# A change to a kernel

A Trainium2 kernel in raw Bass. Each change is traced through the code before it is run; then its result is given, and at the end why.

## The inputs

From the reference program:

~~~python
D_MODEL = 1024
BATCH = 1
SEQ = 256
DEPTH = 2
HEAD_DIM = 64
ATTN_Q_HEADS = 8
ATTN_KV_HEADS = 2
ATTN_GROUP = ATTN_Q_HEADS // ATTN_KV_HEADS
ATTN_WIDTH = ATTN_Q_HEADS * HEAD_DIM
ATTN_KV_WIDTH = ATTN_KV_HEADS * HEAD_DIM
WINDOW = 128
ATTN_BLOCK = 128
RWKV_HEADS = 8
RWKV_WIDTH = RWKV_HEADS * HEAD_DIM
DECAY_LORA = 64
ICLR_LORA = 64
GATE_LORA = 128
RWKV_SIZES = (RWKV_WIDTH, RWKV_WIDTH, RWKV_WIDTH, DECAY_LORA, ICLR_LORA, GATE_LORA)
RWKV_COLS = sum(RWKV_SIZES)
RWKV_LN_EPS = 64e-5
RET_HEADS = 8
RET_WIDTH = RET_HEADS * HEAD_DIM
RET_CHUNK = 128
ROPE_BASE = 10000.0
N_BRANCH = 3
IN_SIZES = (ATTN_WIDTH, ATTN_KV_WIDTH, ATTN_KV_WIDTH, RWKV_COLS,
            RET_WIDTH, RET_WIDTH, RET_WIDTH, RET_WIDTH, N_BRANCH * D_MODEL)
IN_WIDTH = sum(IN_SIZES)
D_FF = -((-8 * D_MODEL) // (3 * 256)) * 256
NORM_EPS = 1e-6
DEPTH_2 = 1
MIX_WIDTH = D_MODEL
MLSTM_WIDTH = MIX_WIDTH // 2
MLSTM_HEADS = 4
MLSTM_HEAD_DIM = MLSTM_WIDTH // MLSTM_HEADS
MLSTM_CHUNK = 128
def setup_inputs(seed=0):
    out = dict(first_inputs(seed))
    for name, value in second_inputs(seed + 1).items():
        if name != "x":
            out[name + "_2"] = value
    return out
def setup_inputs(seed=0):
    import zlib
    import numpy as np
    out = dict(_drawn_inputs(seed))
    spreads = {}
    factors = {'attn_q_norm_g': 8.0,
     'attn_k_norm_g': 8.0,
     'attn_sinks': 29.424,
     'rwkv_w2': 8.0,
     'rwkv_k_k': 7.343,
     'rwkv_k_a': 4.51,
     'rwkv_lnx_g': 4.644,
     'rwkv_lnx_b': 4.991,
     'b_ada_2': 2.696,
     'g_mix_2': 5.49,
     'conv_qk_b_2': 34.292,
     'mlstm_norm_g_2': 8.0,
     'conv_hy_b_2': 3.012,
     'hy_freq_2': 5.851,
     'hyena_norm_g_2': 8.0,
     'g_ffn_2': 5.645,
     'g_final_2': 8.007}
    for name, (base, spread) in spreads.items():
        noise = np.random.default_rng([zlib.crc32(name.encode()), seed]).standard_normal(out[name].shape)
        drawn = base * np.exp(spread * noise) if base else spread * noise
        out[name] = jnp.asarray(drawn.astype(out[name].dtype))
    for name, factor in factors.items():
        out[name] = (out[name] * factor).astype(out[name].dtype)
    return out
~~~

## The kernel

This version passes the check below. Parts that the changes do not touch are left out, as marked.

~~~python
import math
from contextlib import ExitStack
import numpy as np
import concourse.bass as bass
import concourse.mybir as mybir
from concourse.alu_op_type import AluOpType as ALU
F32 = mybir.dt.float32
U32 = mybir.dt.uint32
F32R = mybir.dt.float32r
ACT = mybir.ActivationFunctionType
AX = mybir.AxisListType.X
P = 128
T = 256
TT = T // P
D = 1024
# ... lines 16 to 18 left out
HEADS = 8
HB = HEADS * HD // P
F_FF = 2816
FB = F_FF // P
W_IN = 7680
EPS = 1e-6
# ... lines 25 to 30 stand in the diff
    0, 1, 2, 6, 10, 14, 15, 16, 20, 24, 28, 32, 36)
RW_BLOCKS = 14
H2, DH2 = 4, 128
EXPERTS, CAP, F_E = 16, 32, 2048
IN2 = 3600
RING, SLOT = 3, 4096
# ... lines 37 to 67 left out
BLOCK = 1 << BASE_LEVEL
# ... lines 69 to 75 left out
    before = sum(2 if m in TILED else 1 for m in SPLIT if m < n)
# ... lines 77 to 79 left out
C_ID, C_ONES, C_BD, C_PERM, C_DUP, C_COS, C_SIN = 0, 128, 256, 384, 512, 768, 1024
C_LVL = 1280
C_GRAM = C_LVL + (LEVELS - BASE_LEVEL) * P
C_CAUSAL = C_GRAM + 512
C_BAND = C_CAUSAL + P
# ... lines 85 to 90 left out
D_CS, D_CI, D_MASK, D_Z, D_SEL, D_IOTA, D_TOK, D_NT = 0, 1024, 2048, 3072, 3328, 3840, 4096, 4098
# ... lines 92 to 100 left out
def layer_constants():
# ... lines 102 to 117 left out
        at = C_LVL + (n - BASE_LEVEL) * P
        c[:, at:at + P] = (p // (2 * m) == f // (2 * m)) & (p // m % 2 == 0) & (f // m % 2 == 1)
    for n, keep in enumerate([p > f, p <= f, p < f, p <= f]):
# ... lines 121 to 131 left out
def second_constants():
# ... lines 133 to 149 left out
    for h in range(H2):
# ... lines 151 to 166 left out
def pack_second(a):
    rows = lambda v: np.concatenate([v, np.zeros((P - v.shape[0],) + v.shape[1:], v.dtype)], axis=0)
    b = a["b_in_2"][0]
    bias = np.concatenate([b[:2048], b[2064:]])
# ... lines 171 to 176 left out
def build(nc, io):
    ctx = ExitStack()
    with ctx:
# ... lines 180 to 196 left out
        small = sb("small", [P, 64])
        tri = sb("tri", [P, 2 * TT * HEADS * P])
        solve_tmp = sb("solve_tmp", [P, 144])
# ... lines 200 to 203 left out
        bias = sb("bias", [P, 4])
        PS = ctx.enter_context(nc.psum_tensor("PS", [P, 8, 512], F32))
        def w_(at, *dims):
            n = 1
            for d in dims:
                n *= d
            v = work[:, at:at + n]
            if len(dims) == 2:
                v = v.rearrange("p (a b) -> p a b", b=dims[1])
            if len(dims) == 3:
                v = v.rearrange("p (a b c) -> p a b c", b=dims[1], c=dims[2])
            if len(dims) == 4:
                v = v.rearrange("p (a b c d) -> p a b c d", b=dims[1], c=dims[2], d=dims[3])
            return v
# ... lines 218 to 229 left out
        ident, ones, bd = con[:, C_ID:C_ID + P], con[:, C_ONES:C_ONES + P], con[:, C_BD:C_BD + P]
        perm = con[:, C_PERM:C_PERM + P]
        epsc, lnxc, onec = bias[:, 0:1], bias[:, 1:2], bias[:, 2:3]
        X1, X2, X3 = (w_(n * 1024, HB, T) for n in range(3))
        W1S = w_(2048, HEADS, P)
        LM, Q1 = (tri[:, n * TT * HEADS * P:(n + 1) * TT * HEADS * P].rearrange("p (u s) -> p u s", s=P) for n in range(2))
        Q0 = w_(0, TT * HEADS, P)
        LP = proj[:, B_K:B_K + 4, :].rearrange("p a b -> p (a b)").rearrange("p (c i) -> p c i", i=BLOCK)
        XB = proj[:, B_LORA:B_LORA + 2, :].rearrange("p a b -> p (a b)").rearrange("p (i c) -> p i c", c=BLOCK // 2)
        KK, AT = w_(3072, HB, T), w_(4096, HB, T)
        AR = w_(5120, HB, TT, 2, P)
        GT, Y = w_(7168, HB, T), w_(8192, HB, T)
        GM = w_(9216, HEADS, 3 * P)
        SHIFT = w_(0, RW_BLOCKS, T)
        VTOK, BKT = w_(13312, TT, 512), w_(14336, 2, 512)
        RHS, U, ST = w_(2048, HEADS, HD), w_(2560, HEADS, HD), w_(15872, HB, 2, HD)
        MID, SC, MIDE = small[:, 0:8].rearrange("p (a b) -> p a b", b=TT), small[:, 8:12], small[:, 12:16]
        MX, MM, SK, SUM = small[:, 16:24], small[:, 24:32], small[:, 32:40], small[:, 40:48]
        ATS, SCO, PT = w_(0, 5, T), w_(9216, 1024), w_(10240, HEADS, P)
        KDUP, VATT = w_(1280, 2, T), w_(1792, TT, P)
        DEC, SM = tri[:, 0:HEADS * 3 * P].rearrange("p (h s) -> p h s", s=3 * P), w_(3072, HEADS, 3 * P)
        ROT = w_(12288, HB, T)
        GATED = w_(6144, HB, T)
        VRET, XR = w_(14336, TT, 512), w_(14336, HB, T)
        SQ, STD, RSTD = w_(5120, KD, T), w_(0, T), w_(256, T)
# ... lines 255 to 286 left out
        mod_rows = w_(15360, 512)
# ... lines 288 to 309 left out
        layer_sems = range(z_ready.num, oc_ready.num + 1)
        assert sorted(s.num for s in L.values()) == list(layer_sems)
# ... lines 312 to 322 left out
        def hrow(h):
            return slice(HD * (h % 2), HD * (h % 2) + HD)
        def matrix(t, h):
            return HEADS * t + HEADS // 2 * (h % 2) + h // 2
        c2 = w_(12288, D_WORK)
        c3 = cond.rearrange("p k n -> p (k n)")[:, 0:D_N - D_WORK]
        p2 = w_(16384, P2_N)
# ... lines 330 to 333 left out
        MASK2 = c2[:, D_MASK:D_MASK + 1024]
        FILT, KF = w_(0, TT, 4, 512), w_(4096, TT, 2, 2, 512)
        HYW3, DELTA = w_(8192, 2048), w_(10240, 2048)
        YF = w_(10240, TT, 2, 512)
        TMP = w_(8192, 4, 512)
        WIN = proj[:, 56:60, :].rearrange("p a b -> p (a b)").rearrange("p (a b) -> p a b", b=512)
        ZTOK = WIN
# ... lines 341 to 353 stand in the diff
        XS = proj[:, 8:24, :].rearrange("p e (k s) -> p e k s", s=CAP)
        XSE = proj[:, 24, :].rearrange("p (k s) -> p k s", s=CAP)
        PICK = rounded("pick", "proj", 25 * T, [TT, 512])
        GE = proj[:, 29, :]
        flat = lambda a: proj[:, a:a + 2, :].rearrange("p a b -> p (a b)")
        HSE, HE, HTE, YE = flat(32), flat(34), flat(36), flat(38)
# ... lines 360 to 368 left out
        E2F = w_(0, 4, T)
        G_STAT = stat[:, 0:4 * TT]
        more_slots = w_(0, 4, SLOT)
# ... lines 372 to 381 left out
            return tri[:, 0:SLOT] if at == RING else more_slots[:, at - RING - 1, :]
        def place_full(m):
            return place_sems[PLACES[turn(m) % RING_E]]
        def expert_full(pair, m):
            return PLACE_BASE[PLACES[turn(m) % RING_E]] + 16 * (PAIR * EXPERT_SLOTS // RING_E * pair + turn(m) // RING_E + 1)
        def first_slot(m):
# ... lines 388 to 394 stand in the diff
            moe_sum vec2 out_done place6 place7 h2_scaled z_conv ye_last""".split()
        again = list(L.values())
# ... lines 397 to 403 stand in the diff
         moe_sum, vec2, out_done, place6, place7, h2_scaled, z_conv, ye_last) = (S[n] for n in names2)
        BASE2 = START + LAYERS * LAYER_BLOCKS
        FULL2 = 32 * LAYERS * LAYER_SLOTS // RING
        place_sems = ring_full + [place6, place7]
        PLACE_BASE = [FULL2 + 32 * 5, FULL2 + 32 * 3, FULL2 + 32 * 4] + [0] * (RING_E - RING)
# ... lines 409 to 414 left out
        def second_sync(sp, load, by_rows):
# ... lines 416 to 480 left out
            for n, last in enumerate(OUT_ENDS):
                k = slice(OUT_ENDS[n - 1] + 1 if n else 0, last + 1)
# ... lines 483 to 487 left out
        def second_tensor(pe):
            nt = nc.tensor
            def token_sums(bank, x, lo=0, hi=2, last=2):
                for t in range(TT):
                    for k in range(lo, hi):
                        mm = nt.matmul(PS[:, bank + t, 0:1], x[:, k, P * t:P * (t + 1)], ones[:, 0:1], start=(k == 0), stop=(k == last - 1))
                return mm
            def token_rows(bank):
                for t in range(TT):
                    mm = nt.transpose(PS[:, bank, T + P * t:T + P * (t + 1)], N_STAT[:, t:t + 1].broadcast_to([P, P]), ident)
                mm.then_inc(ss2, 1)
            def four_columns(bank, src, signal):
                for b in range(4):
                    for t in range(TT):
                        c = TT * b + t
                        mm = nt.matmul(PS[:, bank, c:c + 1], src[:, b, P * t:P * (t + 1)], ones[:, 0:1], start=True, stop=True)
                mm.then_inc(signal, 1)
            def four_rows(bank, n):
                pe.wait_ge(r_rs, n)
                for b in range(4):
                    for t in range(TT):
                        c, at = TT * b + t, T * (b % 2) + P * t
                        mm = nt.transpose(PS[:, bank + b // 2, at:at + P], G_STAT[:, c:c + 1].broadcast_to([P, P]), ident)
                mm.then_inc(r_wide, 1)
            def product(q, weight, moving, kn, n_blocks=2, m=P, scaled=None):
                if q >= 2:
                    if q - 2 < 16:
                        pe.wait_ge(act2, q - 1)
# ... lines 516 to 563 left out
            def mlstm():
                pe.wait_ge(act2, 8)
                pe.wait_ge(kf_out, 6)
                for t in range(TT):
                    for b in range(H2):
                        mm = nt.transpose(PS[:, 4 + t, P * b:P * (b + 1)], proj[:, 8 + b, P * t:P * (t + 1)], ident)
                mm.then_inc(m_tr, 1)
# ... lines 571 to 604 stand in the diff
                n = q - 16
                for k in range(lo, hi):
                    at = 2048 * (n % 2) + 256 * k + P * b
                    mm = nt.matmul(PS[:, OUT_BANK[n], T * b:T * (b + 1)], ring[:, out_place(n), at:at + P], hT[:, k, :],
                                   start=(k == 0), stop=(k == KD - 1))
# ... lines 610 to 625 stand in the diff
                            mm = nt.matmul(PS[:, 2 + 2 * kt + s, :], CS[:, t, s, P * kt:P * (kt + 1)], ZTOK[:, t, :], start=(t == 0), stop=(t == 1))
                        return mm
                    for kt in range(TT):
                        if kt == 1:
                            pe.wait_ge(cat_ready if o else m_h, 1 if o else H2)
                        spectrum(kt, 0)
# ... lines 632 to 652 left out
                for k in range(KD):
                    nt.matmul(PS[:, 5, 0:EXPERTS], mod[:, 24 + k:25 + k].broadcast_to([P, P]), wrt[:, k, :], start=(k == 0), stop=(k == KD - 1))
                for odd in range(2):
                    for half in range(2):
                        c = EXPERTS + 4 * odd
                        nt.matmul(PS[64 * half:64 * half + 64, 5, c:c + 4], ident[:, odd::2], mod[:, 24 + half:32:2], start=True, stop=True)
                pe.wait_ge(r_sq, 2)
                four_columns(2, E2F, r_ss)
            def out():
# ... lines 662 to 664 left out
                pe.wait_ge(act2, 16)
# ... lines 666 to 683 left out
            def route():
# ... lines 685 to 691 left out
                def turned_tokens(lo, hi):
                    for i in range(lo, hi):
                        t, g = i // 2, i % 2
                        for b in range(4):
                            mm = nt.transpose(PS[:, 4 + i, P * b:P * (b + 1)], TOKENS[:, 4 * g + b, P * t:P * (t + 1)], ident)
# ... lines 697 to 699 left out
                for t in range(TT):
                    mm = nt.transpose(PS[0:EXPERTS, 3, P * t:P * (t + 1)], LOG[:, t, :], ident)
# ... lines 702 to 707 left out
                nt.matmul(PS[:, 3, :], ones[0:EXPERTS, :], DIAG[0:EXPERTS, :], start=True, stop=True).then_inc(row_ready, 1)
                pe.wait_ge(topk_done, 2)
                for a in range(2):
                    mm = nt.matmul(PS[:, 2, EXPERTS * a:EXPERTS * (a + 1)], REP[:, a, :, :].rearrange("p a b -> p (a b)"),
                                   ident[0:EXPERTS, 0:EXPERTS], start=True, stop=True)
# ... lines 713 to 733 left out
            def turned(e):
                pe.wait_ge(he_ready, e + 1)
                for c in range(4):
                    mm = nt.transpose(PS[:, 4, P * c:P * (c + 1)], HE[:, c::4], ident)
# ... lines 738 to 760 left out
            def scatter(lo, hi):
                for b in range(lo, hi):
                    src = (YE, YE2)[b // 4]
# ... lines 764 to 837 left out
        def second_scalar(act):
            na = nc.scalar
            def root(n):
                act.wait_ge(ss2, (1, 3, 4)[n - 1])
                at = (2, 6, 2)[n - 1]
                na.activation(N_STAT, PS[:, at:at + TT, 0], ACT.Sqrt, bias=epsc, scale=1.0 / D).then_inc(std2, 1)
            def shifted():
                for k in range(KD):
                    act.wait_ge(h2_scaled, k + 1)
                    na.activation(hT[:, k, :], hT[:, k, :], ACT.Identity, bias=mod[:, k:k + 1]).then_inc(h2_ready, 1)
            def four_roots(n):
                act.wait_ge(r_ss, n)
                na.activation(G_STAT, PS[:, 2, 0:4 * TT], ACT.Sqrt, bias=epsc, scale=1.0 / P).then_inc(r_std, 1)
# ... lines 851 to 853 left out
            def proj_out(lo, hi):
                for q in range(lo, hi):
                    act.wait_ge(block_done, BASE2 + q + 1)
                    at = IN2_BLOCKS[q // 2]
                    for b in range(2):
                        if at is None:
                            n = 2 * (q % 2) + b
                            ins = na.activation(G4[0:H2, n, :], PS[0:H2, q % 2, T * b:T * (b + 1)], ACT.Identity,
                                                bias=p2[0:H2, P2_BG + n:P2_BG + n + 1])
                        else:
                            n = at + 2 * (q % 2) + b
                            ins = na.activation(proj[:, n, :], PS[:, q % 2, T * b:T * (b + 1)], ACT.Sigmoid if at == 12 else ACT.Identity,
                                                bias=p2[:, P2_BIN + n:P2_BIN + n + 1])
                    ins.then_inc(act2, 1)
            def filter_windows(lo, hi):
                for i in range(lo, hi):
# ... lines 870 to 872 left out
                    na.activation(WIN[:, i % 2, :], DELTA[:, 512 * c:512 * (c + 1)], ACT.Exp, scale=c3[:, D_NT - D_WORK + t:D_NT - D_WORK + t + 1]).then_inc(f_win, 1)
            def filter_spectra(lo, hi):
                for i in range(lo, hi):
                    o, s, kt = i // 4, i // 2 % 2, i % 2
                    act.wait_ge(kf_ready, i + 1)
                    na.activation(KF[:, kt, o, s, :], PS[:, 4 + i % 4, :], ACT.Copy).then_inc(kf_out, 1)
# ... lines 879 to 892 left out
            na.activation(LF[0:H2], LF[0:H2], ACT.Exp, scale=-1.0).then_inc(ln_rows, 1)
            act.wait_ge(ln_rows, 1)
            na.activation(LF[0:H2], LF[0:H2], ACT.Ln, bias=onec[0:H2, :]).then_inc(ln_rows, 1)
# ... lines 896 to 898 left out
            proj_out(7, 8)
            filter_spectra(4, 8)
            act.wait_ge(m_tr, 1)
            for t in range(TT):
                na.activation(VT2[:, t, :], PS[:, 4 + t, :], ACT.Copy).then_inc(m_out, 1)
            act.wait_ge(rows_ready, 2)
# ... lines 905 to 916 stand in the diff
                    act.wait_ge(z_tr, 2 * o + t + 1)
                    na.activation(ZTOK[:, t, :], PS[:, 6 + t if o else (7, 0)[t], :], ACT.Copy).then_inc(z_out, 1)
                if o == 0:
                    act.wait_ge(m_h, H2)
                    na.activation(E2F, HS2, ACT.Square).then_inc(r_sq, 1)
                    four_roots(1)
            four_roots(2)
            na.activation(LOG_SHIFT, PS[:, 5, 0:EXPERTS], ACT.Copy)
            na.activation(TOKEN_SHIFT, PS[:, 5, EXPERTS:EXPERTS + KD], ACT.Copy)
# ... lines 926 to 929 left out
            na.activation(bias[:, 3:4], onec, ACT.Exp)
            act.wait_ge(rt_max, 1)
            na.activation(LOG, LOG, ACT.Exp).then_inc(rt_exp, 1)
# ... lines 933 to 937 left out
            na.activation(IG.rearrange("p a b -> p (a b)"), PS[:, 2, 0:32], ACT.Copy).then_inc(ix_out, 1)
            for k in range(KD):
                act.wait_ge(xs_psum, k + 1)
                na.activation(XS[:, :, k, :], banks(4 + k % 4, 1, EXPERTS, CAP), ACT.Identity, bias=TOKEN_SHIFT[:, 4 * (k % 2) + k // 2:4 * (k % 2) + k // 2 + 1]).then_inc(xs_out, 1)
            with act.Fori(0, EXPERTS) as e:
# ... lines 943 to 945 left out
                na.activation(HTE, PS[:, 4, :], ACT.Copy).then_inc(ht_out, 1)
            na.activation(bias[:, 3:4], onec, ACT.Sqrt)
            for n in range(4):
                x = slice(2 * n, 2 * n + 2)
                act.wait_ge(moe_sum, n + 1)
                na.activation(SQ2[:, x, :], xT[:, x, :], ACT.Square).then_inc(sq2, 1)
                if n == 0:
                    act.wait_ge(expert_slots, EXPERT_SLOTS * (EXPERTS + 1))
                    na.activation(YE2, PS[:, 4, :], ACT.Copy).then_inc(ye_last, 1)
            root(3)
        def second_vector(dve):
            nv = nc.vector
            count = [0]
            def link(ins):
                count[0] += 1
                ins.then_inc(vec2, 1)
                dve.wait_ge(vec2, count[0])
            def add_squares(sq, n):
                x = slice(2 * n, 2 * n + 2)
# ... lines 965 to 971 left out
            def token_roots(n):
                dve.wait_ge(std2, n)
                return nv.reciprocal(N_STAT, N_STAT)
# ... lines 975 to 1002 left out
            def conv(dst, src, w, b, lo, hi, blocks):
                tap = lambda i, j: p2[:, w + blocks * j + i:w + blocks * j + i + 1]
                u = lambda i: proj[:, src + i, :]
# ... lines 1006 to 1015 left out
                if src == 0:
# ... lines 1017 to 1019 left out
            def mlstm():
                f = G4[0:H2, 1::2, :]
                i_ = G4[0:H2, 0::2, :]
                lf, bb, aa, nm, emr, zer = (a[0:H2] for a in (LF, BB, AA, NM, EMR, ZER))
                dve.wait_ge(act2, 6)
# ... lines 1025 to 1031 left out
                link(nv.tensor_tensor_scan(bb[:, 1, ::-1], zer[:, 0, :], lf[:, 1, ::-1], 0.0, ALU.add, ALU.add))
                link(nv.tensor_tensor(aa, i_, bb, ALU.subtract))
                link(nv.tensor_tensor_scan(nm[:, 0, :], zer[:, 0, :], aa[:, 0, :], NEG, ALU.add, ALU.max))
                nv.tensor_tensor_scan(nm[:, 1, ::-1], zer[:, 0, :], aa[:, 1, ::-1], NEG, ALU.add, ALU.max).then_inc(rows_ready, 1)
                dve.wait_ge(rows_ready, 1)
                link(nv.tensor_tensor(emr, bb, nm, ALU.add))
# ... lines 1038 to 1068 stand in the diff
                dve.wait_ge(r_std, n)
                nv.reciprocal(G_STAT, G_STAT).then_inc(r_rs, 1)
            def group_norm(n, x, gain, at, gate):
                dve.wait_ge(r_wide, n)
                wide = banks((4, 6)[n - 1], 2, 4, T)
                for b in range(4):
                    ins = nv.scalar_tensor_tensor(hT[:, at + b, :], x[:, b, :], p2[:, gain + b:gain + b + 1], wide[:, b, :], ALU.mult, ALU.mult)
# ... lines 1076 to 1080 left out
            def hyena():
                z = HX2[:, 8:12, :]
                dve.wait_ge(m_h, H2)
                for o in range(2):
                    for kt in range(TT):
                        dve.wait_ge(u2_ready, TT * o + kt + 1)
                        x, f = PS[:, 2 + 2 * kt:4 + 2 * kt, :], KF[:, kt, o, :, :]
                        for n, (a, b) in enumerate(((0, 0), (1, 1), (0, 1), (1, 0))):
# ... lines 1089 to 1095 left out
                    for half in range(2):
# ... lines 1097 to 1102 left out
                        nv.tensor_tensor(zh, zh, HX2[:, 4 * o + half:4 * o + 4:2, :], ALU.mult).then_inc(z_ready2, 1)
                        dve.wait_ge(z_ready2, 2 * o + half + 1)
# ... lines 1105 to 1108 left out
                    if o == 0:
                        dve.wait_ge(act2, 16)
# ... lines 1111 to 1119 left out
            def low_tokens(lo, hi):
                for i in range(lo, hi):
                    t, c = i // 2, slice(512 * (i % 2), 512 * (i % 2) + 512)
# ... lines 1123 to 1125 left out
            def route():
                m, s = ST4[:, 0:TT], ST4[:, TT:2 * TT]
                wide = lambda a: a.unsqueeze(2).broadcast_to([P, TT, EXPERTS])
# ... lines 1129 to 1134 left out
                nv.tensor_tensor(LOG, LOG, wide(m), ALU.subtract).then_inc(rt_max, 1)
# ... lines 1136 to 1138 left out
                link(nv.reciprocal(s, s))
                nv.tensor_tensor(LOG, LOG, wide(s), ALU.mult).then_inc(rt_prob, 1)
# ... lines 1141 to 1157 left out
                eye = ident[0:EXPERTS, 0:EXPERTS].unsqueeze(2).broadcast_to([EXPERTS, EXPERTS, CAP])
                nv.tensor_tensor(DIAG[0:EXPERTS, :].rearrange("p (e s) -> p e s", s=CAP), eye,
                                 IDXF.unsqueeze(1).broadcast_to([EXPERTS, EXPERTS, CAP]), ALU.mult).then_inc(diag_ready, 1)
                for a, src in enumerate((IDXF, VAL)):
                    ins = nv.tensor_copy(REP[:, a, :, :], src.unsqueeze(1).broadcast_to([EXPERTS, 4, CAP]))
# ... lines 1163 to 1229 left out
            for n, last in enumerate(OUT_ENDS):
                k = slice(OUT_ENDS[n - 1] + 1 if n else 0, last + 1)
                wide = PS[:, 4, T:2 * T].unsqueeze(1).broadcast_to([P, k.stop - k.start, T])
                nv.tensor_tensor(hT[:, k, :], hT[:, k, :], wide, ALU.mult).then_inc(h2_ready, 1)
        block = ctx.enter_context(nc.Block())
        @block.sync
        def _(sp):
            def load(slot, pieces):
                for dst, src in pieces:
                    sp.dma_start(dst, src).then_inc(ring_full[slot], 16)
# ... lines 1240 to 1279 left out
        def _(pool):
            pool.memset(bias[:, 0:1], EPS).then_inc(bias_set, 1)
            pool.memset(bias[:, 1:2], LNX_EPS).then_inc(bias_set, 1)
            pool.memset(bias[:, 2:3], 1.0).then_inc(bias_set, 1)
            for l in range(LAYERS):
# ... lines 1285 to 1290 left out
                pool.memset(w_(9216, 2048), 0.0).then_inc(gm_zero, 1)
                pool.wait_ge(block_done, done(l, N_PROJ - 1))
                pool.memset(w_(9216 + 2048, 1024), 0.0).then_inc(gm_zero, 1)
# ... lines 1294 to 1306 left out
        def _(pe):
# ... lines 1308 to 1520 left out
            def rwkv_grams(t):
# ... lines 1522 to 1529 left out
                for h in range(HEADS):
                    bk = 2 + h % 2 + 2 * (h // 2 % 2)
# ... lines 1532 to 1537 left out
            def rwkv_levels(l):
# ... lines 1539 to 1541 left out
                for lev in range(BASE_LEVEL, LEVELS):
                    last = lev == LEVELS - 1
                    for pair in range(0, GROUPS, 2):
# ... lines 1545 to 1552 left out
                        for g in (pair, pair + 1):
# ... lines 1554 to 1557 left out
                            for i in range(4):
                                bk, c = 2 + 2 * (g % 2) + i // 2, 2 * P * (i % 2)
# ... lines 1560 to 1651 left out
            def rwkv_norm_and_retention(l):
                def scores(lo, hi):
                    for i in range(lo, hi):
                        h = SCORE_HEADS[i]
                        o, b, bk = hrow(h), h // 2, 2 + h % 2 + 2 * (h // 2 % 2)
# ... lines 1657 to 1679 left out
                for h in range(HEADS):
# ... lines 1681 to 1683 left out
                    bk, c = 2 + b // 2, T * (b % 2)
# ... lines 1685 to 1694 left out
            def mix(l, br, lo, hi):
                src, at, ready = ((proj, B_AQ, oa_out), (Y, 0, ob_ready), (proj, B_RQ, oc_ready))[br]
# ... lines 1697 to 1787 left out
        def _(act):
# ... lines 1789 to 1798 left out
            def high_weights(l, *slots):
                for n in slots:
# ... lines 1801 to 1806 left out
                    na.activation(high(n)[:, w], ring[:, n % RING, w], ACT.Copy).then_inc(high_ready, 1)
# ... lines 1808 to 1822 left out
            def norm_root(m):
                act.wait_ge(ss_ready, m + 1)
                na.activation(STD, PS[:, 2, 0:T], ACT.Sqrt, bias=epsc, scale=1.0 / D).then_inc(std_ready, 1)
# ... lines 1826 to 1829 left out
            def lora_outputs():
                for n, (dst, col) in enumerate(((X1, PL_W0), (AT, PL_A0))):
                    act.wait_ge(lora_done, n + 1)
                    for b in range(HB):
                        na.activation(dst[:, b, :], PS[:, 2 + 2 * n + b // 2, T * (b % 2):T * (b % 2 + 1)], ACT.Sigmoid,
                                      bias=par[:, col + b:col + b + 1]).then_inc(lora_out, 1)
                act.wait_ge(lora_done, 3)
                for n in range(2):
                    na.activation(GT[:, 2 * n:2 * n + 2, :].rearrange("p a b -> p (a b)"), PS[:, 6 + n, :], ACT.Copy).then_inc(lora_out, 1)
            def rwkv_prep():
# ... lines 1840 to 1842 left out
                for t in range(TT):
                    na.activation(VTOK[:, t, :], PS[:, 4 + t, :], ACT.Copy).then_inc(tok_out, 1)
            def rwkv_exponentials():
                act.wait_ge(cum_ready, 2)
                na.activation(X1[:, :, :], X1[:, :, :], ACT.Exp, scale=-KAPPA).then_inc(exps_ready, 1)
                na.activation(X3[:, :, :], X2[:, :, :], ACT.Exp, scale=-KAPPA).then_inc(exps_ready, 1)
                act.wait_ge(exps_ready, 2)
                na.activation(X2[:, :, :], X2[:, :, :], ACT.Exp, scale=KAPPA).then_inc(exps_ready, 1)
                na.activation(MIDE, MID[:, :, 1], ACT.Exp, scale=-KAPPA).then_inc(exps_ready, 1)
            def rwkv_decayed():
                act.wait_ge(tok_ready, 2)
                for n in range(2):
                    na.activation(BKT[:, n, :], PS[:, 6 + n, :], ACT.Copy).then_inc(tok_out, 1)
            def rwkv_blocks_transposed(t):
                act.wait_ge(tq_ready, t + 1)
                for n in range(2):
                    g = 2 * t + n
                    na.activation(Q0[:, 4 * g:4 * g + 4, :].rearrange("p a b -> p (a b)"), PS[:, 6 + n, :], ACT.Copy).then_inc(q0_ready, 1)
            def rwkv_chunk(t):
# ... lines 1862 to 1864 left out
                for odd in range(2):
                    na.activation(RHS[:, odd::2, :], banks(6 + odd, 1, HB, HD), ACT.Copy).then_inc(rhs_out, 1)
                act.wait_ge(u_ready, t + 1)
                na.activation(U[:, :, :].rearrange("p a b -> p (a b)"), PS[:, 2, :], ACT.Copy).then_inc(u_out, 1)
                act.wait_ge(y_ready, t + 1)
                na.activation(Y[:, :, P * t:P * (t + 1)], banks(3, 1, HB, P), ACT.Copy).then_inc(y_out, 1)
            def rwkv_norm():
                act.wait_ge(vr_ready, 1)
                for t in range(TT):
                    na.activation(VRET[:, t, :], PS[:, t, :], ACT.Copy).then_inc(vr_out, 1)
                act.wait_ge(ln_ss, 2)
                na.activation(LN_STAT, PS[:, 6, 0:4 * HB], ACT.Sqrt, bias=lnxc, scale=1.0 / HD).then_inc(ln_std, 1)
            def attention(l):
                act.wait_ge(att_ss, 1)
                na.activation(ATT_STAT, PS[:, 2, 0:4 * (HB + 1)], ACT.Sqrt, bias=epsc, scale=1.0 / HD).then_inc(att_std, 1)
                act.wait_ge(att_tr, 1)
                na.activation(VATT[:, :, :].rearrange("p a b -> p (a b)"), PS[:, 6, 0:T], ACT.Copy).then_inc(att_kv, 1)
# ... lines 1882 to 1884 left out
                na.activation(KDUP[:, :, :].rearrange("p a b -> p (a b)"), PS[:, 5, :], ACT.Copy).then_inc(att_kv, 1)
                proj_out(l, 21, 22)
                tile_highs(l, 24)
                for r, (t, heads) in enumerate(ROUNDS):
                    act.wait_ge(sc_max, r + 1)
                    na.activation(SCO, SCO, ACT.Exp).then_inc(sc_exp, 1)
                    na.activation(SK[:, 0:len(heads)], SK[:, 0:len(heads)], ACT.Exp).then_inc(sc_exp, 1)
# ... lines 1892 to 1896 left out
                    na.activation(PT[:, :, :].rearrange("p a b -> p (a b)"), banks(6, 2), ACT.Copy).then_inc(pt_out, 1)
# ... lines 1898 to 1900 left out
                    na.activation(proj[:, B_AQ + b0:B_AQ + b1, P * t:P * (t + 1)],
                                  PS[:, 4, P * b0:P * b1].rearrange("p (a b) -> p a b", b=P), ACT.Copy).then_inc(oa_out, 1)
            def retention():
                act.wait_ge(oc_psum, 1)
                na.activation(proj[:, B_RQ:B_RQ + HB, :].rearrange("p a b -> p (a b)"), banks(2, 2), ACT.Copy).then_inc(oc_out, 1)
                act.wait_ge(oc_ss, 1)
                na.activation(OC_STAT, PS[:, 2, 0:4 * HB], ACT.Sqrt, bias=epsc, scale=1.0 / HD).then_inc(oc_std, 1)
# ... lines 1908 to 1928 left out
            for lo, hi in FIRST_COLUMNS:
# ... lines 1930 to 1932 left out
                na.activation(first_columns(high_0, lo, hi), first_columns(ring[:, 0, :], lo, hi), ACT.Copy).then_inc(high_ready, 1)
# ... lines 1934 to 2004 left out
        def _(dve):
            nv = nc.vector
            count = [0]
            def link(ins):
                count[0] += 1
                ins.then_inc(vec_order, 1)
                dve.wait_ge(vec_order, count[0])
# ... lines 2012 to 2048 left out
            def norm_scale(m):
                dve.wait_ge(std_ready, m + 1)
                nv.reciprocal(RSTD, STD).then_inc(rstd_ready, 1)
# ... lines 2052 to 2078 left out
            def rwkv_prep(l):
# ... lines 2080 to 2095 left out
                nv.tensor_tensor(x2c, x2c, mid.unsqueeze(2).broadcast_to([P, 8, P]), ALU.subtract).then_inc(cum_ready, 1)
# ... lines 2097 to 2121 left out
            def rwkv_triangles(t):
                mask = con[:, C_GRAM:C_GRAM + P].bitcast(U32).unsqueeze(1).broadcast_to([P, 4, P])
                dve.wait_ge(lm_zero, 1)
                dve.wait_ge(l_ready, t + 1)
                for n in range(2):
                    nv.copy_predicated(LM[:, HEADS * t + 4 * n:HEADS * t + 4 * n + 4, :], mask, banks(4 + 2 * t + n, 1, 4, P)).then_inc(l_taken, 1)
            def diagonal_blocks(lo, hi):
                dve.wait_ge(l_taken, GROUPS)
                for n in range(lo, hi):
                    c = slice(BLOCK * n, BLOCK * (n + 1))
                    src = LM[c, :, c].rearrange("p u c -> p c u").unsqueeze(2).broadcast_to([BLOCK, BLOCK, 2, TT * HEADS])
# ... lines 2133 to 2153 left out
            def rwkv_grams(t):
# ... lines 2155 to 2158 left out
                mask = con[:, C_GRAM + P:C_GRAM + 4 * P].bitcast(U32)
                for h in range(HEADS):
# ... lines 2161 to 2163 left out
                    nv.copy_predicated(GM[:, h, :], mask, PS[:, 2 + h % 2 + 2 * (h // 2 % 2), 0:3 * P]).then_inc(gram_taken, 1)
# ... lines 2165 to 2212 left out
            def attention(l):
# ... lines 2214 to 2246 left out
                for rnd, (t, heads) in enumerate(ROUNDS):
                    n, w = len(heads), P * (t + 1)
                    s = SCO.rearrange("p (a b) -> p a b", b=w)
                    wide = lambda a: a[:, 0:n].unsqueeze(2).broadcast_to([P, n, w])
                    mask = con[:, C_BAND:C_BAND + w] if t else con[:, C_CAUSAL:C_CAUSAL + P]
# ... lines 2252 to 2268 left out
                    nv.tensor_tensor(s, s, wide(SUM), ALU.mult).then_inc(p_ready, 1)
# ... lines 2270 to 2281 left out
            def rwkv_norm_and_retention(l):
                def scores(lo, hi):
# ... lines 2284 to 2477 left out
~~~

## The check

Each version is built for the chip and then run in the instruction-level simulator with its race detector on. The run must end, and the outputs must be finite and agree with the reference within bounds. A version can fail by a data race, a semaphore race, a deadlock, NaN or inf, wrong values, a read of memory that it has not written, or a refusal by the build. The simulator fills memory that was never written with NaN and refuses most reads of bytes that still belong to an earlier tile.

## Change 1, to the kernel above

~~~diff
--- before.py
+++ after.py
@@ -25,6 +25,7 @@
 LNX_EPS = 64e-5
 KAPPA = math.exp(-0.5)
 NEG = -1e30
+BIG = 3e38
 QKV, RW, RET0, GATE0 = 0, 768, 2560, 4608
 IN_ORDER = [512, 1024, 1536, 2048, 0] + list(range(2560, W_IN, 512))
 B_AK, B_AV, B_R, B_K, B_V, B_LORA, B_GD, B_AQ, B_RQ, B_RK, B_RV, B_RG, B_GATE = (
@@ -341,13 +342,16 @@
         YT_BANK = [6, 0, 7, 1]
         OUT_BANK = [3, 1, 0, 1]
         OUT_ENDS = [3, 5, 7]
-        E2, EMS, NUM = w_(0, 2, TT, T), w_(1024, 2, T), w_(1536, 2, T)
+        E2, SMASK, NUM = w_(0, 2, TT, T), w_(1024, 2, 2, P), w_(1536, 2, T)
+        ON_DIAGONAL, OFF_DIAGONAL = slice(0, 4, 3), slice(1, 7, 5)
         HS2 = w_(2048, H2, T)
         LF, BB = (tri[:, n * 512:(n + 1) * 512].rearrange("p (a b) -> p a b", b=T) for n in range(2))
         VT2 = proj[:, 48:52, :].rearrange("p a b -> p (a b)").rearrange("p (a b) -> p a b", b=512)
         G4 = proj[:, 52:56, :]
         AA, NM, EMR, ZER = (proj[:, b:b + 2, :] for b in (0, 2, 4, 6))
-        ACOL = small[:, 0:16].rearrange("p (d t h) -> p d t h", t=TT, h=H2)
+        COLS = solve_tmp[:, 0:32]
+        ACOL, ECOL = (COLS[:, c:c + 16].rearrange("p (d t h) -> p d t h", t=TT, h=H2) for c in (0, 16))
+        RCOL = solve_tmp[:, 32:36]
         gs1, gs2 = small[:, 16:24], small[:, 24:32]
         QK2, HX2 = proj[:, 28:36, :], proj[:, 36:48, :]
         tok_high, tok_low = rounded("tok_high", "proj", 0, [TT, D]), rounded("tok_low", "proj", 49 * T, [TT, D])
@@ -388,7 +392,7 @@
             return m + 1 if m < EXTRA else m
         names2 = """two_loaded f_hid f_arg f_sin f_abs f_win f_h f_filt f_sum kf_ready kf_out
             sq2 ss2 std2 h2_ready act2 dve2 conv_ready conv_act gate_rows ln_rows rows_ready em_rows
-            m_tr m_out m_s m_em m_emo m_arg m_exp m_w m_num m_h
+            m_tr m_out m_s m_em m_den m_rs m_exp m_w m_num m_h
             z_tr z_out u2_ready yf_ready yt_ready z_ready2 r_sq r_ss r_std r_rs r_wide cat_ready
             tok2 tok2_out tok2_low rt_logit rt_max rt_exp rt_prob rt_tr topk_done ix_ready ix_out diag_ready row_ready pick_ready xs_psum xs_out
             expert_slots xs_staged ge_ready hs_ready he_ready ht_ready ht_out ye_ready scattered
@@ -397,7 +401,7 @@
         S = {n: again[i - 1] if 0 < i <= len(again) else sem(n) for i, n in enumerate(names2)}
         (two_loaded, f_hid, f_arg, f_sin, f_abs, f_win, f_h, f_filt, f_sum, kf_ready, kf_out,
          sq2, ss2, std2, h2_ready, act2, dve2, conv_ready, conv_act, gate_rows, ln_rows, rows_ready, em_rows,
-         m_tr, m_out, m_s, m_em, m_emo, m_arg, m_exp, m_w, m_num, m_h,
+         m_tr, m_out, m_s, m_em, m_den, m_rs, m_exp, m_w, m_num, m_h,
          z_tr, z_out, u2_ready, yf_ready, yt_ready, z_ready2, r_sq, r_ss, r_std, r_rs, r_wide, cat_ready,
          tok2, tok2_out, tok2_low, rt_logit, rt_max, rt_exp, rt_prob, rt_tr, topk_done, ix_ready, ix_out, diag_ready, row_ready, pick_ready, xs_psum, xs_out,
          expert_slots, xs_staged, ge_ready, hs_ready, he_ready, ht_ready, ht_out, ye_ready, scattered,
@@ -571,34 +575,59 @@
                 project(8, 9)
                 pe.wait_ge(m_out, 2)
                 pe.wait_ge(rows_ready, 2)
-                for d in range(2):
-                    for t in range(TT):
-                        at = 4 * (2 * d + t)
-                        mm = nt.transpose(PS[:, 5, at:at + 4], AA[0:H2, d, P * t:P * (t + 1)], ident[0:H2, 0:H2])
+                for n, src in enumerate((AA, EMR)):
+                    if n:
+                        pe.wait_ge(em_rows, 1)
+                    for d in range(2):
+                        for t in range(TT):
+                            at = 16 * n + 4 * (2 * d + t)
+                            mm = nt.transpose(PS[:, 5, at:at + 4], src[0:H2, d, P * t:P * (t + 1)], ident[0:H2, 0:H2])
                 mm.then_inc(m_tr, 1)
-                pe.wait_ge(em_rows, 1)
                 pe.wait_ge(conv_act, 1)
                 pe.wait_ge(kf_out, 8)
                 for h in range(H2):
                     if h:
-                        pe.wait_ge(m_h, h)
+                        pe.wait_ge(m_exp, h)
                     sel = c2[0:H2, D_SEL + P * h:D_SEL + P * (h + 1)]
-                    nt.matmul(PS[:, 3, :], sel, NM[0:H2, :, :].rearrange("p a b -> p (a b)"), start=True, stop=True)
-                    nt.matmul(PS[:, 4, :], sel, EMR[0:H2, :, :].rearrange("p a b -> p (a b)"), start=True, stop=True).then_inc(m_em, 1)
+                    nt.matmul(PS[:, 3, :], sel, NM[0:H2, :, :].rearrange("p a b -> p (a b)"), start=True, stop=True).then_inc(m_em, 1)
                     for j in range(TT):
                         mm = nt.matmul(PS[:, 2, T * j:T * (j + 1)], QK2[:, 4 + h, P * j:P * (j + 1)], QK2[:, h, :], start=True, stop=True)
                     mm.then_inc(m_s, 1)
                     project(9 + 2 * h, 10 + 2 * h)
                     pe.wait_ge(m_w, h + 1)
+                    if h:
+                        pe.wait_ge(m_h, h)
                     for d in range(2):
-                        for j in range(TT):
-                            nt.matmul(PS[:, 5, T * d:T * (d + 1)], VT2[:, j, P * h:P * (h + 1)], E2[:, d, j, :], start=(j == 0), stop=(j == 1))
+                        for t in range(TT):
+                            c, reach = TT * d + t, range(t, TT) if d else range(t + 1)
+                            for j in reach:
+                                mm = nt.matmul(PS[:, 4, c:c + 1], E2[:, d, j, P * t:P * (t + 1)], ones[:, 0:1],
+                                               start=(j == reach[0]), stop=(j == reach[-1]))
+                    mm.then_inc(m_den, 1)
                     for d in range(2):
-                        for j in range(TT):
-                            mm = nt.matmul(PS[:, 6, T * d:T * (d + 1)], ones, E2[:, d, j, :], start=(j == 0), stop=(j == 1))
-                    mm.then_inc(m_num, 1)
+                        far, near = (1, 0) if d else (0, 1)
+                        nt.matmul(PS[:, 5, T * d:T * (d + 1)], VT2[:, far, P * h:P * (h + 1)], E2[:, d, far, :], start=True, stop=False)
+                        mm = nt.matmul(PS[:, 5, T * d + P * near:T * d + P * (near + 1)], VT2[:, near, P * h:P * (h + 1)],
+                                       E2[:, d, near, P * near:P * (near + 1)], start=False, stop=True)
                     if h < H2 - 1:
                         project(10 + 2 * h, 11 + 2 * h)
+                    else:
+                        z_turned(0)
+                    pe.wait_ge(m_rs, h + 1)
+                    for c in range(4):
+                        mm = nt.transpose(PS[:, 6, P * c:P * (c + 1)], RCOL[:, c:c + 1].broadcast_to([P, P]), ident)
+                    mm.then_inc(m_num, 1)
+            def z_turned(o):
+                if o == 0:
+                    pe.wait_ge(z_conv, 1)
+                    pe.wait_ge(act2, 15)
+                for t in range(TT):
+                    for i, b in enumerate((0, 2, 1, 3)):
+                        if o and t == 0 and i % 2 == 0:
+                            pe.wait_ge(z_ready2, i // 2 + 1)
+                        bk = 6 + t if o else (7, 0)[t]
+                        mm = nt.transpose(PS[:, bk, P * b:P * (b + 1)], HX2[:, 8 + b, P * t:P * (t + 1)], ident)
+                    mm.then_inc(z_tr, 1)
             def out_loaded(n):
                 pe.wait_ge(ring_full[out_place(n)], out_full(n))
             def out_part(q, b, lo, hi):
@@ -610,16 +639,8 @@
                 return mm
             def hyena():
                 for o in range(2):
-                    if o == 0:
-                        pe.wait_ge(z_conv, 1)
-                        pe.wait_ge(act2, 15)
-                    for t in range(TT):
-                        for i, b in enumerate((0, 2, 1, 3)):
-                            if o and t == 0 and i % 2 == 0:
-                                pe.wait_ge(z_ready2, i // 2 + 1)
-                            bk = 6 + t if o else (7, 0)[t]
-                            mm = nt.transpose(PS[:, bk, P * b:P * (b + 1)], HX2[:, 8 + b, P * t:P * (t + 1)], ident)
-                        mm.then_inc(z_tr, 1)
+                    if o:
+                        z_turned(1)
                     def spectrum(kt, t):
                         pe.wait_ge(z_out, 2 * o + t + 1)
                         for s in range(2):
@@ -905,12 +926,15 @@
             na.activation(EMR[0:H2], EMR[0:H2], ACT.Exp, scale=-1.0).then_inc(em_rows, 1)
             proj_out(8, 9)
             act.wait_ge(m_tr, 2)
-            na.activation(small[:, 0:16], PS[:, 5, 0:16], ACT.Copy).then_inc(m_out, 1)
+            na.activation(COLS, PS[:, 5, 0:32], ACT.Copy).then_inc(m_out, 1)
+            act.wait_ge(m_out, 3)
             for h in range(H2):
                 act.wait_ge(m_em, h + 1)
-                na.activation(EMS.rearrange("p a b -> p (a b)"), PS[:, 4, :], ACT.Copy).then_inc(m_emo, 1)
-                act.wait_ge(m_arg, h + 1)
-                na.activation(E2, E2, ACT.Exp).then_inc(m_exp, 1)
+                for d in range(2):
+                    for j in range(TT):
+                        lo, hi = (0, P * (j + 1)) if d else (P * j, T)
+                        ins = na.activation(E2[:, d, j, lo:hi], PS[:, 3, T * d + lo:T * d + hi], ACT.Exp, bias=ACOL[:, d, j, h:h + 1])
+                ins.then_inc(m_exp, 1)
                 proj_out(9 + 2 * h, min(11 + 2 * h, 16))
             for o in range(2):
                 for t in range(TT):
@@ -1038,31 +1062,31 @@
                 nv.tensor_scalar(nm, nm, -1.0, None, ALU.mult).then_inc(rows_ready, 1)
                 dve.wait_ge(rows_ready, 2)
                 dve.wait_ge(m_out, 3)
-                e1 = E2.rearrange("p d j t -> p (d j t)")
+                e_diagonal, mask = (x.rearrange("p d (q s) -> p d q s", s=P)[:, :, ON_DIAGONAL, :]
+                                    for x in (E2.rearrange("p d j t -> p d (j t)"), MASK2.rearrange("p (d n) -> p d n", d=2)))
+                e_beside = E2.rearrange("p d j t -> p (d j t)").rearrange("p (q s) -> p q s", s=P)[:, OFF_DIAGONAL, :]
+                scores = PS[:, 2, :].rearrange("p (q s) -> p q s", s=P)
+                rcol, wide = RCOL.rearrange("p (d t) -> p d t", t=TT), PS[:, 6, :]
                 for h in range(H2):
-                    dve.wait_ge(m_em, h + 1)
-                    for d in range(2):
-                        for j in range(TT):
-                            ins = nv.tensor_scalar(E2[:, d, j, :], PS[:, 3, T * d:T * (d + 1)], ACOL[:, d, j, h:h + 1], 0.0, ALU.add, ALU.min)
-                    ins.then_inc(m_arg, 1)
+                    dve.wait_ge(m_s, h + 1)
+                    link(nv.scalar_tensor_tensor(SMASK, scores[:, ON_DIAGONAL, :].unsqueeze(1).broadcast_to([P, 2, 2, P]), DH2 ** -0.5, mask,
+                                                 ALU.mult, ALU.mult))
                     dve.wait_ge(m_exp, h + 1)
-                    link(nv.tensor_tensor(e1, e1, MASK2, ALU.mult))
-                    dve.wait_ge(m_s, h + 1)
-                    e3 = E2.rearrange("p d j t -> p d (j t)")
-                    nv.scalar_tensor_tensor(e3, PS[:, 2, :].unsqueeze(1).broadcast_to([P, 2, 512]), DH2 ** -0.5, e3, ALU.mult, ALU.mult)\
-                        .then_inc(m_w, 1)
+                    nv.scalar_tensor_tensor(e_diagonal, e_diagonal, BIG, SMASK, ALU.min, ALU.mult)
+                    nv.scalar_tensor_tensor(e_beside, scores[:, 1:3, :], DH2 ** -0.5, e_beside, ALU.mult, ALU.mult).then_inc(m_w, 1)
                     lo, hi = max(4 * h - 2, 0), min(4 * h + 2, 12)
                     dve.wait_ge(act2, 8 + hi // 2)
                     conv(HX2, 16, P2_CHW, P2_CHB, lo, hi, 12)
                     if h == H2 - 1:
                         dve.sem_inc(z_conv, 1)
+                    dve.wait_ge(m_den, h + 1)
+                    den = PS[:, 4, 0:4].rearrange("p (d t) -> p d t", t=TT)
+                    link(nv.scalar_tensor_tensor(rcol, den, -1.0, ECOL[:, :, :, h], ALU.mult, ALU.max))
+                    link(nv.tensor_tensor(rcol, den, rcol, ALU.max))
+                    nv.reciprocal(rcol, rcol).then_inc(m_rs, 1)
                     dve.wait_ge(m_num, h + 1)
-                    dve.wait_ge(m_emo, h + 1)
-                    ems = EMS.rearrange("p a b -> p (a b)")
                     num = NUM.rearrange("p a b -> p (a b)")
-                    link(nv.scalar_tensor_tensor(num, PS[:, 6, :], -1.0, ems, ALU.mult, ALU.max))
-                    link(nv.tensor_tensor(num, PS[:, 6, :], num, ALU.max))
-                    link(nv.reciprocal(num, num))
+                    link(nv.tensor_copy(num, wide))
                     link(nv.tensor_tensor(num, PS[:, 5, :], num, ALU.mult))
                     nv.tensor_tensor(HS2[:, h, :], NUM[:, 0, :], NUM[:, 1, :], ALU.add).then_inc(m_h, 1)
             def group_roots(n):
~~~

### Trace

1. The hunks in order.
   - `BIG = 3e38` is a new immediate.
   - Views: `EMS` becomes `SMASK`, work columns 1024..1535. `COLS` takes `solve_tmp` 0..31 (`ACOL` 0..15, `ECOL` 16..31) and `RCOL` takes 32..35. Two block slices are added.
   - Semaphores: `m_emo`, `m_arg` are renamed `m_den`, `m_rs` in both lists at the same positions.
   - PE: `EMR` is transposed into bank 5. The denominator goes to bank 4 as columns, the numerator to bank 5 over causal blocks, and reciprocals are turned into bank 6. `z_turned(0)` moves inside head 3.
   - ACT: one copy of 32 columns, then four Exp per head, with bias, straight from bank 3.
   - DVE: mask product, clamp, two weight products, column reciprocal, and a copy of bank 6.

2. Space and views. `E2` holds 2·2·256 = 1024 columns, `SMASK` 512 at 1024, `NUM` 512 at 1536, `HS2` from 2048. Nothing overlaps. `solve_tmp` has 144 columns and 36 are used. Its earlier users are in left-out lines. `FILT` covered columns 0..4095, and PE waits `kf_out` 8 before head 0, ahead of `m_em` 1 and `m_s` 1, so the filter matmuls have read it first.

3. Are the blocks right? Per direction, q = 2j + t-half. `slice(0, 4, 3)` gives q 0 and 3, the diagonal. Over eight blocks `slice(1, 7, 5)` gives 1 and 6: d=0 (j0,t1) and d=1 (j1,t0). `scores[:, 1:3, :]` gives (j0,t1), (j1,t0), in the same order.

4. Which parts of `E2` are written? ACT gives d=0 j=0 0..256, d=0 j=1 128..256, d=1 j=0 0..128, d=1 j=1 0..256. The denominator for d=0 reads j in `range(t + 1)` and for d=1 `range(t, TT)`: exactly those blocks. The numerator for d=0 uses j=0 over 256 columns, then j=1 over 128..255. For d=1 it uses j=1 over all, then j=0 over 0..127. No stale block is read.

5. Bank 5 flags. The first matmul of d=0 has `start=True`, clears the bits and sets columns 0..255. The near one, with `start=False`, adds on 128..255. The d=1 start clears the whole bank's bits, but d=0 is complete by then and data stays. Near for d=1 adds on 256..383, whose bits are set. Columns 0..127 never see `stop=True`. The PSUM page of the Trainium skill says `last_mm` has no observable effect, so the read is sound on the chip.
   Bank 4 has four one-column groups, each finished before the next start, so clearing does no harm.

6. Column layout. Transposes go to 16n + 4(2d+t) + h. `ACOL` and `ECOL`, rearranged "(d t h)" from 0 and 16, match. The second source waits `em_rows` 1. ACT increments it before `proj_out(8, 9)` and before its `m_tr` 2 wait, so there is no cycle. The copy raises `m_out` to 3; ACT waits for that itself before the bias pointer, and DVE waits 3 too.

7. Exp without the old clamp at 0: can inf spread? `NM` is the negated running maximum, so off-diagonal allowed pairs give arguments ≤ 0. Only masked pairs inside a diagonal block can be positive. `ALU.min` with 3e38 turns inf finite, and the zero in `SMASK` makes it 0. Valid diagonal entries are ≤ 1 and keep their value times score·scale.

8. Semaphores for `E2`, heads 0, 1, 3. ACT writes head h after `m_em` h+1, raised by the `NM` matmul. PE issued that after all reads of head h-1, and the TensorE page has matmuls completing in program order. DVE's writes of head h-1 precede `m_w` h, which PE awaited.
   Bank 3 is rewritten after `m_exp` h = 1 for head 1 and 3 for head 3. Bank 2 is rewritten after `m_w` h. Bank 4 is next written after `m_rs` h, already awaited in the preceding trip. Banks 5 and 6 follow `m_h` h. `RCOL` is rewritten after DVE waited `m_num` h, so the transposes have read it.

9. Deadlock in the loop?
   - Head 0: PE raises `m_em` and `m_s`, projects block 9, and waits `m_w` 1. DVE needs `m_s` 1 and `m_exp` 1, both available. DVE conv waits `act2` 9 (block 8), already evacuated. `m_den` 1 comes without DVE beyond `m_w`. Then `m_rs` 1, transposes, `m_num` 1, `m_h` 1.
   - Head 1: conv waits 11. ACT's `proj_out(9, 11)` needs block 10, projected in head 0 before the `m_rs` wait.
   - Head 2: conv waits 13, and block 12 is projected in head 1.
   - Head 3: conv waits 14. `z_turned(0)` waits `z_conv` 1, issued by DVE before its `m_den` 4 wait, and `act2` 15, supplied by ACT's `proj_out(13, 15)` in head 2, whose block 14 PE projects in head 2. Both arrive.

10. `z_turned(0)` banks. Bank 0 last held block 14, evacuated at `act2` 15. Bank 7 held filter spectra, evacuated at `kf_out` 8. ACT copies banks 7 and 0 while PE transposes into bank 6: different banks. `ZTOK` is proj 56..59, apart from `VT2` 48..51 and `G4`. The function's `def` follows `mlstm`, but the name is resolved on the call. Hyena's first spectra write banks 2 and 3 after `m_w` 4, which implies `m_exp` 4. Banks 4 and 5 wait `m_h` 4.

11. DVE arithmetic. `link` fences SMASK before the clamp. The two in-place products touch disjoint blocks and the last raises `m_w`; queue order is strict FIFO. `rcol` = max(-den, e^-m), then max(den, ·), then reciprocal, linked between. Each op has one PSUM input; bank 6 is copied to SBUF before the product with bank 5. Transposing `RCOL[:, c]` broadcast gives value[t] on every partition at P·c, c = 2d+t, the layout of `NUM`.

12. Operand ranks. The `SMASK` and `e_diagonal` instructions carry free dims [2, 2, 128] with offsets 0, 384, 512, 896, which do not merge: three free dims plus an immediate in `scalar_tensor_tensor`. Is that encodable? The DVE operand page says the three-pattern 3-D form `s3s3d3_tt` has no immediates. It does not give the layout of this instruction, and the printed passing lines use at most two free dims there. This stays open as a build risk.

13. Weighing. Values, fences and waits close. The riskiest new access is ACT's Exp into `E2`, closed by `m_em` h+1 behind PE's in-order reads. The unresolved item is the three-dim pattern of step 12, which would be a build refusal if the form allows only two. The forecast is a pass, with that reserve.

Verdict before the run: it passes the check (chance of passing: 64 in 100).

### Result

The version was refused by the build.

~~~text
AssertionError: scalar_tensor_tensor: in0 lowers to [[4096, 128], [0, 2], [384, 2], [1, 128]], which has 3 free dimensions of more than one element; the compiler back end takes at most two besides the partition dimension (contiguous dimensions merge: slice or rearrange the operand so that they do, or issue one scalar_tensor_tensor per outer index) (the compiler back end: "ScalarTensorTensor instruction requires 2D or 3D inputs")
  line 2028, in build: @block.vector
  line 2472, in _: second_vector(dve)
  line 1243, in second_vector: mlstm()
  line 1072, in mlstm: link(nv.scalar_tensor_tensor(SMASK, scores[:, ON_DIAGONAL, :].unsqueeze(1).broadcast_to([P, 2, 2, P]), DH2 ** -0.5, mask,
~~~

## Trying a fix

Step 12 found this. The message's `[0, 2], [384, 2], [1, 128]` are direction, `ON_DIAGONAL` block and column of `scores`, against a limit of two free dimensions. The `e_diagonal` product has the same rank. Both need one instruction per direction, which keeps every operand's values.

~~~diff
--- before.py
+++ after.py
@@ -1070,8 +1070,10 @@
                 for h in range(H2):
                     dve.wait_ge(m_s, h + 1)
-                    link(nv.scalar_tensor_tensor(SMASK, scores[:, ON_DIAGONAL, :].unsqueeze(1).broadcast_to([P, 2, 2, P]), DH2 ** -0.5, mask,
-                                                 ALU.mult, ALU.mult))
+                    for d in range(2):
+                        link(nv.scalar_tensor_tensor(SMASK[:, d, :, :], scores[:, ON_DIAGONAL, :], DH2 ** -0.5, mask[:, d, :, :],
+                                                     ALU.mult, ALU.mult))
                     dve.wait_ge(m_exp, h + 1)
-                    nv.scalar_tensor_tensor(e_diagonal, e_diagonal, BIG, SMASK, ALU.min, ALU.mult)
+                    for d in range(2):
+                        nv.scalar_tensor_tensor(e_diagonal[:, d, :, :], e_diagonal[:, d, :, :], BIG, SMASK[:, d, :, :], ALU.min, ALU.mult)
                     nv.scalar_tensor_tensor(e_beside, scores[:, 1:3, :], DH2 ** -0.5, e_beside, ALU.mult, ALU.mult).then_inc(m_w, 1)
                     lo, hi = max(4 * h - 2, 0), min(4 * h + 2, 12)
~~~

With the direction fixed, `scores`, `mask` and `e_diagonal` keep two free dimensions each, and the `SMASK` block merges to one. `e_beside` already has two. `link` counts the extra instruction itself, and `m_w` still rises once, after the last weight product. The open risk is what the refusal hid: the partial accumulation in bank 5, whose columns 0..127 never see a stop, and the waits that moved around it. The trace closed those on the chip's rules, so a pass is likelier. Chance of passing: 77 in 100.

The patched version produced NaN or inf.

~~~text
NonfiniteError: dt.float32@PS_set+1536:[[4096, 128], [1, 256]]_acted has 2002 nonfinite elements, 6.109619140625%
~~~

### A second try, on top of the first

The rank fault is gone and a fault it hid shows. `PS_set+1536` is bank 3, and `[1, 256]` fits only ACT's Exp for d = 0, j = 0. Its result has 2002 nonfinite values of 128 · 256 = 32768. Pairs with a later key, 8128 in the first diagonal block, can exceed the running maximum in `NM`; their argument is positive and Exp overflows. The old `ALU.min` with 0.0 bounded the argument; change 1's `BIG` bounds the result, after the failing instruction. Step 7 missed that. The four diagonal blocks need the clamp before Exp, and the two others, never positive, can still come straight from bank 3. DVE supplies the clamp; ACT must wait for it, also because both read bank 3. `m_rs` can carry this, twice per head.

~~~diff
--- before.py
+++ after.py
@@ -614,5 +614,5 @@
                     else:
                         z_turned(0)
-                    pe.wait_ge(m_rs, h + 1)
+                    pe.wait_ge(m_rs, 2 * h + 2)
                     for c in range(4):
                         mm = nt.transpose(PS[:, 6, P * c:P * (c + 1)], RCOL[:, c:c + 1].broadcast_to([P, P]), ident)
@@ -931,8 +931,11 @@
             for h in range(H2):
                 act.wait_ge(m_em, h + 1)
+                act.wait_ge(m_rs, 2 * h + 1)
                 for d in range(2):
+                    lo, hi = P * (1 - d), P * (2 - d)
+                    na.activation(E2[:, d, d, lo:hi], PS[:, 3, T * d + lo:T * d + hi], ACT.Exp, bias=ACOL[:, d, d, h:h + 1])
                     for j in range(TT):
-                        lo, hi = (0, P * (j + 1)) if d else (P * j, T)
-                        ins = na.activation(E2[:, d, j, lo:hi], PS[:, 3, T * d + lo:T * d + hi], ACT.Exp, bias=ACOL[:, d, j, h:h + 1])
+                        own = E2[:, d, j, P * j:P * (j + 1)]
+                        ins = na.activation(own, own, ACT.Exp)
                 ins.then_inc(m_exp, 1)
                 proj_out(9 + 2 * h, min(11 + 2 * h, 16))
@@ -1069,4 +1072,10 @@
                 rcol, wide = RCOL.rearrange("p (d t) -> p d t", t=TT), PS[:, 6, :]
                 for h in range(H2):
+                    dve.wait_ge(m_em, h + 1)
+                    for d in range(2):
+                        for j in range(TT):
+                            ins = nv.tensor_scalar(E2[:, d, j, P * j:P * (j + 1)], PS[:, 3, T * d + P * j:T * d + P * (j + 1)],
+                                                   ACOL[:, d, j, h:h + 1], 0.0, ALU.add, ALU.min)
+                    ins.then_inc(m_rs, 1)
                     dve.wait_ge(m_s, h + 1)
                     for d in range(2):
~~~

Every diagonal argument is now at most 0, so Exp gives at most 1. DVE writes `E2` after `m_em` h+1, behind PE's reads of head h-1, and bank 3 is rewritten only after `m_exp`. `m_rs` rises to 2h+1 and 2h+2, both from DVE in order. ACT's new wait needs only work that earlier trips supply, so no cycle forms. The partial accumulation in bank 5 has not yet been reached by a run, and remains the main risk. Chance of passing: 77 in 100.

The patched version passed the check.

The run confirms both patches together; none of the three hunks of the second was tested alone, and the patched version was not run on a chip. Together the patches remove both faults. The second fault is one of the check: `ALU.min` with `BIG` and a zero in `SMASK` would have turned an inf in a masked pair into 0, so no wrong output was shown. It gives up Exp straight from bank 3 for the diagonal blocks, and ACT now waits for DVE. `BIG` is left idle. "Fits only" is false: `lora_outputs` reads the same range at n = 0, b = 2, with Sigmoid. "Only work that earlier trips supply" is false too: the clamp waits for this trip's `m_em`. That bank 5 "has not yet been reached by a run" was not shown either, since the nonfinite message does not name the head.

## Why change 1 failed

Two rules decide the case. The first comes from the refusal: a `scalar_tensor_tensor` operand may keep at most two free dimensions after contiguous ones merge. The removed product kept to that, because it ran over whole directions of 512 contiguous columns and never picked blocks with a step.

The second comes from the nonfinite error of the second run: the check refuses an activation result that is inf or NaN where it is produced, whatever a later instruction makes of it. So a masked pair needs its bound on the argument of Exp. Before the change, `ALU.add` with `ALU.min` and 0.0 on DVE gave ACT an argument of at most 0 for every pair, and the product with `MASK2` then removed the masked ones. The change took that bound away, also where a query's running maximum does not include the key: a later key for d = 0, an earlier one for d = 1.

On a chip. The build refuses this version, so no program exists and nothing reaches a chip.

The trace in hindsight. Step 12 had the first place. It counted "free dims [2, 2, 128] with offsets 0, 384, 512, 896, which do not merge", then left it "open as a build risk", and step 13 forecast a pass. Those offsets belong to `e_diagonal` and to `mask`; step 12 did not work out the broadcast `scores`. Its own remark that the printed passing lines use at most two free dims deserved more weight.

Step 7 went wrong on the second. It saw that masked pairs in a diagonal block can be positive and asked whether inf can spread, but accepted a clamp that runs after Exp. The check looks at the Exp result itself. The "Values, fences and waits close" of step 13 is false for the same reason.

Step 4's ranges hold. Step 8 named the rewrites of bank 3 for heads 1 and 3 and gave the right waits. Step 11 relied on "queue order is strict FIFO"; for the products this is harmless, because they touch disjoint blocks, but the VectorE page says such order does not make a same-engine read after write safe. The order of step 9 was run to its end in the version with both patches, with two more waits per head in it (ACT on `m_rs`, DVE on `m_em`).

To carry over. When a change slices an operand of `scalar_tensor_tensor` with a step, or broadcasts one, write each operand out as step and count pairs, merge what is contiguous, and count the free dimensions against two. When it moves a clamp from the argument of Exp to its result, ask whether Exp itself can overflow.
